# Transformer forward pass with gated mixers, cross-attention and a linear recurrence

A Trainium2 kernel in Tile, and a series of changes to it. Each change is traced through the code, then its result is given.

The kernel runs two layers of mixer, cross-attention and feed-forward over 256 tokens of width 1024, then a last block with attention, a linear recurrence and an MLP. For `mm_a` and `mm_b`, each fp32 operand is split into a rounded F32R part and its remainder, and every product is three TensorE matmuls accumulated in one PSUM group. `Stream` loads weight chunks in a fixed order, splits them, and hands them to `mm_a` (weights stationary) or `mm_b` (activations stationary). TensorE follows the order of the code through `manual_schedule`, while Tile orders the other engines by its semaphores and tile slots. Generators kept in `self.back` and calls kept in `self.due` fill in attention and recurrence tails, advanced by `tick` each time a weight chunk is taken.

## The inputs

The reference program's inputs, by name, type and shape:

~~~text
x: float32 [1, 256, 1024]
mem: float32 [1, 256, 1024]
w_in: float32 [2, 1024, 5632]
b_gate: float32 [2, 3072]
a_sink: float32 [2, 8]
b_q_gain: float32 [2, 64]
b_k_gain: float32 [2, 64]
c_ln_g: float32 [2, 512]
c_ln_b: float32 [2, 512]
c_ws: float32 [2, 4, 128, 128]
c_bs: float32 [2, 4, 128]
w_branch: float32 [2, 3, 512, 1024]
w_mix_out: float32 [2, 1024, 1024]
ln1_g: float32 [2, 1024]
ln1_b: float32 [2, 1024]
x_wq: float32 [2, 1024, 512]
x_wkv: float32 [2, 1024, 1024]
x_wo: float32 [2, 512, 1024]
ln2_g: float32 [2, 1024]
ln2_b: float32 [2, 1024]
f_w_up: float32 [2, 1024, 5632]
f_conv_k: float32 [2, 3, 5632]
f_conv_b: float32 [2, 5632]
f_w_down: float32 [2, 2816, 1024]
ln3_g: float32 [2, 1024]
ln3_b: float32 [2, 1024]
norm_mix_2: float32 [1, 1024]
w_in_2: float32 [1, 1024, 7344]
conv_w_2: float32 [1, 4, 1344]
conv_b_2: float32 [1, 1344]
gate_a_w_2: float32 [1, 4, 336, 336]
gate_a_b_2: float32 [1, 4, 336]
gate_x_w_2: float32 [1, 4, 336, 336]
gate_x_b_2: float32 [1, 4, 336]
lru_lambda_2: float32 [1, 1344]
phi_k_pe_2: float32 [1, 32, 64]
phi_k_w1_2: float32 [1, 2048, 256]
phi_k_w2_2: float32 [1, 256, 64]
phi_v_pe_2: float32 [1, 32, 64]
phi_v_w1_2: float32 [1, 2048, 256]
phi_v_w2_2: float32 [1, 256, 64]
q_norm_2: float32 [1, 64]
kc_norm_2: float32 [1, 64]
ks_norm_2: float32 [1, 64]
kw_norm_2: float32 [1, 64]
rel_bias_2: float32 [32, 16]
proj_a_2: float32 [1, 1344, 1024]
proj_b_2: float32 [1, 1024, 1024]
w_out_2: float32 [1, 1024, 1024]
norm_mlp_2: float32 [1, 1024]
w_mlp_in_2: float32 [1, 1024, 4096]
w_mlp_out_2: float32 [1, 4096, 1024]
~~~

## The kernel

This version passes the check below. Parts that the changes do not touch are left out, as marked.

~~~python
import math
from contextlib import ExitStack
from functools import partial
from itertools import chain
import numpy as np
import concourse.bass as bass
import concourse.tile as tile
from concourse import mybir
from concourse.masks import make_identity
F32 = mybir.dt.float32
F32R = mybir.dt.float32r
I32 = mybir.dt.int32
AF = mybir.ActivationFunctionType
OP = mybir.AluOpType
AX = mybir.AxisListType
S = 256
D = 1024
L1 = 2
DFF = 2816
NFF = DFF // 128
DRNN = 1344
RT = 12
RW = 112
ALPHA = (2 * L1) ** 0.25
LN_EPS = 1e-5
RMS_EPS = 1e-6
NEG = -1e30
MAGIC = 0x5F3759DF
LRU_ORDER = [("u", 0), ("g", 0), ("b", 0), ("u", 1), ("g", 1), ("b", 1), ("u", 2), ("g", 2), ("b", 2), ("u", 3),
             ("g", 3), ("b", 3)]
NSA = (5,) * 4 + (2,) * 12, 4, 2
ATT = (2,) * 8 + (1, 2) * 4, 4, 2
CROSS = (1,) * 4, 2, 1
KV_LAG, KB_LAG, Q_LAG, QB_LAG, GV_LAG = 4, 7, 4, 5, 2
RSTD_LAG = 2
TURN = 2
WARM = 7
DUE = 10
BACK = 20
EARLY = 6, 9, 16, 16
CROSS_LAG = 4, 3
def pack_a(w, nw=128, kw=128, per=8):
    k, n = w.shape
    t = w.reshape(k // kw, kw, n // nw, nw).transpose(2, 0, 1, 3).reshape(-1, kw, nw)
    c = t.shape[0] // per
    return np.ascontiguousarray(t.reshape(c, per, kw, nw).transpose(0, 2, 1, 3).reshape(c, kw, per * nw))
def pack_b(w):
    k, n = w.shape
    t = w.reshape(k // 128, 128, n // 512, 512).transpose(2, 0, 1, 3).reshape(-1, 2, 128, 512)
    return np.ascontiguousarray(t.transpose(0, 2, 1, 3).reshape(-1, 128, 1024))
def feat(v, w=128):
    v = np.asarray(v)
    return np.moveaxis(v.reshape(v.shape[:-1] + (v.shape[-1] // w, w)), -1, 0)
def _bucket(d):
    d = np.maximum(d, 0)
    df = np.maximum(d.astype(np.float32), np.float32(1.0))
    large = 16 + (np.log(df / np.float32(16)) / np.float32(math.log(8.0)) * np.float32(16)).astype(np.int32)
    return np.where(d < 16, d, np.minimum(large, 31))
def layout(x):
    f = {k: np.asarray(v) for k, v in x.items()}
    o = {}
    def rows(a):
        return np.ascontiguousarray(a.reshape(2, 128, -1).transpose(1, 0, 2))
    o["x"] = rows(f["x"][0])
    o["xT"] = np.ascontiguousarray(f["x"][0].T.reshape(8, 128, S).transpose(1, 0, 2))
    o["memT"] = np.ascontiguousarray(f["mem"][0].T.reshape(8, 128, S).transpose(1, 0, 2))
    half = 32
# ... lines 68 to 70 left out
    inv2 = 10000.0 ** (-np.arange(16, dtype=np.float32) * (2.0 / 32))
    row = np.repeat(np.arange(S // 64), 64).astype(np.float32)[:, None] * inv2.astype(np.float32)
    col = np.tile(np.arange(64), S // 64).astype(np.float32)[:, None] * inv2.astype(np.float32)
    tabs = np.stack([np.concatenate([c, c], 1), np.concatenate([-s, s], 1),
                     np.concatenate([np.cos(row), np.cos(row), np.cos(col), np.cos(col)], 1),
                     np.concatenate([-np.sin(row), np.sin(row), -np.sin(col), np.sin(col)], 1)], 1)
    o["rope"] = np.ascontiguousarray(tabs.reshape(2, 128, 4, 64).transpose(1, 2, 0, 3).astype(np.float32))
    p, j = np.arange(128)[:, None], np.arange(256)[None]
    m0 = np.where((j >= 128) & (j - 128 > p), NEG, 0.0)
    m1 = np.where((j < 128) & (j < p), NEG, 0.0)
    o["wmask"] = np.ascontiguousarray(np.stack([m0, m1], 1).astype(np.float32))
    swap = np.arange(64).reshape(2, 2, 16)[:, ::-1].reshape(-1)
    for l in range(L1):
        w = f["w_in"][l]
        o[f"qa{l}"] = pack_b(w[:, :512])
        o[f"kv{l}"] = pack_b(np.concatenate([w[:, 512:768], w[:, 1280:1536]], 1))
        o[f"qb{l}"] = pack_b(w[:, 768:1280])
        o[f"u{l}"] = pack_a(w[:, 1536:2048])
        o[f"v{l}"] = pack_b(w[:, 2048:2560])
        o[f"gate{l}"] = pack_a(w[:, 2560:])
        br = f["w_branch"][l].reshape(3, 4, 128, 4, 2, 128).transpose(0, 3, 2, 4, 1, 5)
        o[f"br{l}"] = np.ascontiguousarray(br.reshape(12, 128, 1024))
        o[f"mix{l}"] = pack_b(f["w_mix_out"][l])
        o[f"wq{l}"] = pack_b(f["x_wq"][l])
        o[f"wk{l}"] = pack_a(f["x_wkv"][l][:, :512])
        o[f"wv{l}"] = pack_b(f["x_wkv"][l][:, 512:])
        o[f"wo{l}"] = pack_b(f["x_wo"][l])
        up = f["f_w_up"][l].reshape(D, 2, NFF, 128).transpose(0, 2, 1, 3).reshape(D, 2 * DFF)
        o[f"upb{l}"], o[f"up{l}"] = pack_b(up[:, :512]), pack_a(up[:, 512:])
        o[f"down{l}"] = pack_b(f["f_w_down"][l])
        o[f"feat{l}"] = np.ascontiguousarray(np.concatenate(
            [feat(f["b_gate"][l]), feat(f["f_conv_b"][l]), feat(f["f_conv_k"][l]).reshape(128, -1)], 1))
        o[f"row{l}"] = np.concatenate(
            [f["a_sink"][l], f["b_q_gain"][l], f["b_q_gain"][l][swap], f["b_k_gain"][l], f["b_k_gain"][l][swap],
             f["c_ln_g"][l], f["c_ln_b"][l], f["c_bs"][l].reshape(-1)])
        o[f"wsT{l}"] = np.ascontiguousarray(f["c_ws"][l].transpose(2, 0, 1))
        for n in (1, 2, 3):
            o[f"ln{n}_{l}"] = np.stack([f[f"ln{n}_g"][l], f[f"ln{n}_b"][l]])
    layout2(f, o)
    return o
def layout2(f, o):
# ... lines 112 to 131 left out
    w2 = np.stack([g["phi_k_w2"], g["phi_v_w2"]])
    o["phi2"] = np.ascontiguousarray(w2.reshape(2, 2, 128, 64).transpose(2, 0, 1, 3))
    pe = [g[n].reshape(16, 2, 64).transpose(1, 2, 0).reshape(128, 16) for n in ("phi_k_pe", "phi_v_pe")]
    two = [np.tile(g[n], 2)[:, None] for n in ("q_norm", "ks_norm", "kw_norm")]
    o["feat2"] = np.ascontiguousarray(np.concatenate(two + pe, 1))
    o["rnn"] = np.ascontiguousarray(np.concatenate(
        [feat(g["conv_w"], RW).reshape(RW, -1)] + [feat(g[n].reshape(-1), RW) for n in
                                                   ("conv_b", "gate_a_b", "gate_x_b", "lru_lambda")], 1))
    o["kcg"] = g["kc_norm"]
    o["nmix"], o["nmlp"] = g["norm_mix"], g["norm_mlp"]
    rb = np.concatenate([f["rel_bias_2"], np.full((1, 16), NEG, np.float32)])
    p = np.arange(128)[:, None]
    dist = 128 + p - np.arange(256)[None]
    idx = np.where(dist >= 0, _bucket(dist), 32)
    o["tbias"] = np.ascontiguousarray(rb[idx].transpose(0, 2, 1))
    dc = p[:, :, None] + 128 * np.arange(2)[None, :, None] - (16 * np.arange(15) + 31)[None, None]
    o["cbias"] = np.ascontiguousarray(rb[np.where(dc >= 0, _bucket(dc), 32)].transpose(0, 1, 3, 2))
    o["cval"] = (p >= 31).astype(np.float32)
class Stream:
    def __init__(self, tc, pool, dram, order, tick, ahead=2, raw=4, parts=4):
        self.tc, self.nc, self.pool, self.dram, self.order = tc, tc.nc, pool, dram, order
        self.after, self.until, self.tick = (), 0, tick
        self.place = {}
        self.ahead, self.raw, self.parts = ahead, raw, parts
        self.whole = ("pkv",)
        self.n = self.loaded = self.split = 0
        self.raws, self.hl = {}, {}
    def load(self, i, piece=None):
        key, c = self.order[i]
        a = self.dram[key][c]
        p, w = a.shape
        if piece is None:
            r = self.pool.tile([128, 1024], F32, name="raw", bufs=self.raw)
            self.nc.sync.dma_start(r[:p, :w], a)
            self.raws[i] = (r, p, w)
        else:
            if not piece:
                r = [self.pool.tile([128, 1024], t, name=n, bufs=b)
# ... lines 170 to 179 left out
    def cut(self, i):
# ... lines 181 to 184 left out
        h, l = self.place.pop(i, None) or [self.pool.tile([128, 1024], F32R, name=f"w{c}", bufs=self.parts)
# ... lines 186 to 191 left out
        self.hl[i] = (h, l)
    def take(self, key, upto=None):
        i = self.n
        assert self.order[i][0] == key, (self.order[i], key)
        upto = upto or i + 1 + self.ahead
        if self.order[min(i + 1, len(self.order) - 1)][0] in self.whole:
            upto = i + 1 + next(n for n, (k, _) in enumerate(self.order[i + 1:], 1) if k not in self.whole)
        while self.split < min(upto, len(self.order)):
            while self.loaded < min(self.split + 1, len(self.order)):
                self.load(self.loaded)
                self.loaded += 1
            self.cut(self.split)
            self.split += 1
        while self.loaded < min(self.split + self.raw - 1, len(self.order)):
            self.load(self.loaded)
            self.loaded += 1
        self.n += 1
        self.tick()
        return self.hl.pop(i)
    def take_last(self, key, places, more):
        n, m = self.n, len(places) + 2
        self.place.update((n + 2 + i, t) for i, t in enumerate(places))
        self.place.update((n + m + 2 + i, t) for i, t in enumerate(more))
        return [self.take(key, n + m + 2 + len(more)) for _ in range(m)]
    def hold(self, after):
        self.after, self.until = after, self.split + 2
class Program:
    def __init__(self, ctx, tc, a, out):
        self.ctx, self.tc, self.nc, self.a, self.out = ctx, tc, tc.nc, a, out
        nc = self.nc
        self.base = ctx.enter_context(tc.tile_pool(name="base", bufs=1))
        self.ps = ctx.enter_context(tc.tile_pool(name="ps", bufs=1, space=bass.MemoryType.PSUM))
        wpool = ctx.enter_context(tc.tile_pool(name="w", bufs=1))
        order = []
        def add(key, lo=0, hi=None):
            n = a[key].shape[0]
            order.extend((key, c) for c in range(lo, n if hi is None else hi))
        for l in range(L1):
            for key in ("kv", "qa", "v", "u", "qb"):
                add(f"{key}{l}")
            for b in (2, 0, 1):
                for n in range(4 * b, 4 * b + 4):
                    add(f"gate{l}", 2 * n, 2 * n + 2)
                    add(f"br{l}", n, n + 1)
            add(f"mix{l}")
            add(f"wq{l}")
            add(f"wk{l}", 2 * l, 4)
            add(f"wv{l}")
            add(f"wo{l}")
            if l == 0:
                add("wk1", 0, 1)
            add(f"upb{l}")
            add(f"up{l}")
            if l == 0:
                add(f"down{l}")
                add("wk1", 1, 2)
            else:
                for c in range(NFF):
                    for q in range(len(EARLY)):
                        if EARLY[q] == c:
                            add("q2", q, q + 1)
                    add(f"down{l}", c, c + 1)
        self.order2(add)
        self.now, self.due, self.back, self.prev = 0, [], [], None
        self.w = Stream(tc, wpool, a, order, self.tick)
        self.ident = self.base.tile([128, 128], F32, name="ident")
        make_identity(nc, self.ident)
        warm = self.sc((128, 128))
        for _ in range(WARM):
            nc.tensor.matmul(warm, self.ident, self.ident, start=True, stop=True)
# ... lines 262 to 277 left out
    def k4(self, shape=(128, 1024)):
        return self.base.tile(list(shape), F32, name="k4", bufs=4)
    def k2(self, shape=(128, 512)):
        return self.base.tile(list(shape), F32, name="k2", bufs=5)
    def mm(self, shape=(128, 512)):
        return self.ps.tile(list(shape), F32, name="mm", bufs=4)
    def pr(self, t):
        return self.k2((128, 2, S) if t else (128, 2, 2, 128))
    def sc(self, shape=(128, 2, S)):
        return self.ps.tile(list(shape), F32, name="sc", bufs=2)
    def tp(self, shape=(128, 4, 128)):
        return self.ps.tile(list(shape), F32, name="tp", bufs=2)
# ... lines 290 to 300 left out
    def later(self, n, fn):
        self.due.append((self.now + n, fn))
    def spawn(self, g):
        if next(g, self) is not self:
            self.back.append(g)
    def wait(self):
        return self.tc.issue_after(self.w.last.ins)
    def settle(self):
        while self.due or self.back:
            self.tick()
    def rstd(self, pool, var, eps, n, scale=1.0):
        nc = self.nc
        shape = list(var.shape)
        v, y, t = (pool.tile(shape, F32, name=f"rs_{c}{n}", bufs=2) for c in "vyt")
        nc.vector.tensor_scalar(v, var, float(scale), float(eps), op0=OP.mult, op1=OP.add)
        nc.vector.tensor_scalar(t.bitcast(I32), v.bitcast(I32), 1, None, op0=OP.logical_shift_right)
        nc.vector.tensor_scalar(y.bitcast(I32), t.bitcast(I32), -1.0, float(MAGIC), op0=OP.mult, op1=OP.add)
        for _ in range(3):
            nc.gpsimd.tensor_mul(t, y, y)
            nc.gpsimd.tensor_mul(t, t, v)
            nc.gpsimd.tensor_scalar(t, t, -0.5, 1.5, op0=OP.mult, op1=OP.add)
            nc.gpsimd.tensor_mul(y, y, t)
        return y
    def split(self, h, l, src):
        self.nc.scalar.copy(h, src)
        self.nc.vector.tensor_sub(l, src, h.bitcast(F32))
    def fm(self):
        return (self.fmp.tile([128, 8, S], F32R, name="fmh", bufs=2),
                self.fmp.tile([128, 8, S], F32R, name="fml", bufs=2))
    def mm_a(self, ps, w, xs, nw=128, kw=128, t0=0, start=True, stop=True):
        wh, wl = w
        xh, xl = xs
        n = len(xh)
        for k in range(n):
            c = slice((t0 + k) * nw, (t0 + k + 1) * nw)
            self.nc.tensor.matmul(ps, wh[:kw, c], xh[k], start=start and k == 0, stop=False)
            self.nc.tensor.matmul(ps, wh[:kw, c], xl[k], start=False, stop=False)
            self.nc.tensor.matmul(ps, wl[:kw, c], xh[k], start=False, stop=stop and k == n - 1)
    def mm_b(self, outs, ws, xs, kt, ts=(0, 1)):
        xh, xl = xs
        k0, k_all = kt
        for t in ts:
            r = slice(t * 128, t * 128 + 128)
            for i, (wh, wl) in enumerate(ws):
                for j in range(2):
                    k = k0 + 2 * i + j
                    c = slice(j * 512, j * 512 + 512)
                    self.nc.tensor.matmul(outs[t], xh[:, k, r], wh[:, c], start=k == 0, stop=False)
                    self.nc.tensor.matmul(outs[t], xh[:, k, r], wl[:, c], start=False, stop=False)
                    self.nc.tensor.matmul(outs[t], xl[:, k, r], wh[:, c], start=False, stop=k == k_all - 1)
    def mm_b_first(self, outs, wt, xs):
        (wh, wl), (xh, xl) = wt, xs
        for k in range(2):
            c = slice(k * 512, k * 512 + 512)
            for xp, wp in ((xh, wh), (xl, wh), (xh, wl)):
                for t in range(2):
                    self.nc.tensor.matmul(outs[t], xp[:, k, t * 128:t * 128 + 128], wp[:, c],
                                          start=k == 0 and xp is xh and wp is wh, stop=False)
    def proj_b(self, key, xs, kn=8):
        outs = [self.mm() for _ in range(2)]
        for i in range(kn // 2):
# ... lines 362 to 406 left out
    def take_early(self, key):
        while self.w.order[self.w.n][0] != key:
            self.early.append(self.w.take(self.w.order[self.w.n][0]))
    def proj_last(self, key, xs, kn, places, more, done):
        w, n = self.w, kn // 2
        m = len(places) + 2
        halves = {}
        def step(c, wt, ts):
            half, i = divmod(c, n)
            if half not in halves:
                halves[half] = [self.mm() for _ in range(2)]
            self.mm_b(halves[half], [wt], xs, (2 * i, kn), ts)
            if i == n - 1:
                for t in ts:
                    done(t, half, halves[half][t])
# ... lines 422 to 426 left out
        for t in range(2):
            for i in range(m):
                step(2 * n - m + i, ws[i], (t,))
            yield
    def q(self, op, *args, **kw):
        with self.tc.issue_after(self.prev.ins) if self.prev else ExitStack():
            self.prev = op(*args, **kw)
    def norm_fm(self, t, sq, scale, eps, first, second):
        nc = self.nc
        sd, v, w, y = (self.sm.tile([128, 1], F32, name=n, bufs=2) for n in ("n_sd", "n_v", "n_w", "n_y"))
# ... lines 437 to 448 left out
    def to_fm(self, t, halves, dst):
# ... lines 450 to 452 left out
        for src in halves:
            tp = self.tp()
            for k in range(4):
                nc.tensor.transpose(tp[:, k], src[:, k * 128:k * 128 + 128], self.ident)
            tps.append(tp)
        with self.tc.high_priority():
            for half in range(2):
                ks = slice(half * 4, half * 4 + 4)
                a = nc.scalar.copy(dst[0][:, ks, ts], tps[half])
        yield
        with self.tc.high_priority():
            for half in range(2):
                ks = slice(half * 4, half * 4 + 4)
                v = nc.vector.tensor_sub(dst[1][:, ks, ts], tps[half], dst[0][:, ks, ts].bitcast(F32))
        self.w.hold((a, v))
        yield
    def rooms(self, tiles):
        return [[t.rearrange("p k t -> p (k t)")[:, i * 1024:i * 1024 + 1024] for t in tiles] for i in range(2)]
    def finish(self, wkey, xs, kn, add, norm, key, lead=None, more=0, room=None, second=()):
        with self.tc.tile_pool(name="last", bufs=1) as pool:
            places = [[pool.tile([128, 1024], F32R, name=f"w{c}{i}") for c in "hl"] for i in range(2 + more)]
            behind = self.rooms(self.fm())
            if room:
                places += self.rooms(room)
            if lead:
                behind.append([self.base.tile([128, 1024], F32R, name="k4", bufs=4) for _ in range(2)])
            self.early = []
            if second:
                self.w.place.update(zip((self.w.order.index((key, c)) for c in range(4)), behind + second))
                behind = ()
            product = self.proj_last(wkey, xs, kn, places, behind, add)
            halves = []
            for t in range(2):
                next(product)
                with self.tc.high_priority():
                    halves.append(norm(t))
            dst = self.fm()
            parts = [self.to_fm(t, halves[t], dst) for t in range(2)]
            lead = lead or iter(())
            next(lead, None)
            next(parts[0])
            next(lead, None)
            next(parts[0])
            first = self.proj_first(key, dst)
            next(first)
            next(first)
            if second:
                rest = self.proj_second(key, dst, 2)
                next(rest)
            next(parts[1])
            next(first)
            next(parts[1])
            for outs in first:
                pass
            if second:
                self.query_norm(outs, 0)
                outs = next(rest)
        return dst, outs
    def add_ln(self, x, key, xs, wkey, kn, nkey, then=None, **kw):
# ... lines 512 to 515 left out
        ss, sq = (self.sm.tile([128, 2, 2], F32, name=f"ln_{n}", bufs=2) for n in ("s", "q"))
        m0, mu, d = (self.sm.tile([128, 2, 1], F32, name=f"ln_{n}", bufs=2) for n in ("m0", "mu", "d"))
        def add(t, half, out):
# ... lines 519 to 523 left out
            nc.scalar.activation(self.k2(), x[:, t, c], AF.Square, bias=m0[:, t], accum_out=sq[:, t, half:half + 1])
        def norm(t):
            def first(c):
                self.q(nc.vector.scalar_tensor_tensor, x[:, t, c], x[:, t, c], mu[:, t], lnp[0][:, c], op0=OP.subtract,
                       op1=OP.mult)
            def second(r, c):
                self.q(nc.vector.scalar_tensor_tensor, x[:, t, c], x[:, t, c], r, lnp[1][:, c], op0=OP.mult,
                       op1=OP.add)
                return x[:, t, c]
# ... lines 533 to 558 left out
    def scores(self, s, q, k):
        self.nc.tensor.matmul(s, q, k[0], start=True, stop=False)
        self.nc.tensor.matmul(s, q, k[1], start=False, stop=True)
    def softmax(self, s, scale, sink=None, mask=None):
        nc, pool = self.nc, self.att
        m, su, nm = (pool.tile([128, 2], F32, name=f"sm_{c}", bufs=4) for c in "msn")
        pr = pool.tile([128, 2, S], F32, name="pr", bufs=2)
# ... lines 566 to 589 left out
    def probs_t(self, pr, pt, t):
        tp = self.tp()
        for j in range(2):
            for k in range(2):
                self.nc.tensor.transpose(tp[:, 2 * j + k], pr[:, j, k * 128:k * 128 + 128], self.ident)
        self.nc.scalar.copy(pt[:, :, :, t * 128:t * 128 + 128].rearrange("p j k q -> p (j k) q"), tp)
# ... lines 596 to 649 left out
    def head_norm(self, ps, nh, pool, put, dup=False):
        nc = self.nc
        ss = pool.tile([128, 2, 8], F32, name="hn_ss", bufs=2)
# ... lines 653 to 674 left out
    def mixer(self, l, x, xs, outs):
        nc, tc, w, a = self.nc, self.tc, self.w, self.a
        with ExitStack() as st:
            pool = st.enter_context(tc.tile_pool(name=f"mix{l}", bufs=1))
            row = a[f"row{l}"]
            rowp = pool.tile([128, 264], F32, name="rowp")
            nc.sync.dma_start(rowp, row[None, :264].to_broadcast([128, 264]))
            hb = pool.tile([128, 24], F32, name="hb")
            macc = pool.tile([128, 8, S], F32, name="macc")
            o = {i: (pool.tile([128, 4, S], F32R, name="oh", bufs=2), pool.tile([128, 4, S], F32R, name="ol", bufs=2))
                 for i in (2, 0, 1)}
            with tc.tile_pool(name=f"att{l}", bufs=1) as att:
                self.att = att
                room = [self.fmp.tile([128, 2048], F32, name=f"room{c}", tag=f"fm{c}", bufs=2) for c in "hl"]
                self.mixer_parts(l, x, xs, outs, att, rowp, hb, macc, o, room)
                self.branch(l, 2, xs, pool, hb, macc, o)
                if l == 0:
                    self.spawn(self.load_mem())
                self.branch(l, 0, xs, pool, hb, macc, o)
                merged = self.fm()
                self.branch(l, 1, xs, pool, hb, macc, o, merged)
            return self.add_ln(x, f"ln1_{l}", merged, f"mix{l}", 8, f"wq{l}", more=2)
    def mixer_parts(self, l, x, xs, outs, att, rowp, hb, macc, o, room):
        nc, w, a = self.nc, self.w, self.a
        q = [[att.tile([128, 4, S], F32R, name=f"q{j}", bufs=2) for j in range(2)] for _ in range(2)]
        kz = [[att.tile([128, 2, S], F32R, name=f"k{j}", bufs=2) for j in range(2)] for _ in range(2)]
        va, vb = (att.tile([128, 2, 128], F32, name="v", bufs=2) for _ in range(2))
        tabs = att.tile([128, 4, 2, 64], F32, name="btab")
# ... lines 703 to 718 left out
        def rope_k(t, k, tabs, w, kz, n):
            c = 1024 + 512 * t + (256 if w == 16 else 0)
            kd = room[0][:, c:c + 256].rearrange("p (g a d) -> p g a d", a=2, d=64)
            self.rope_mul(kd, k, tabs, 2, w, att, dup=True)
            self.later(n, partial(put_k, kd, kz, t))
# ... lines 724 to 754 left out
        def norm_v(outs):
            cst = att.tile([128, 2, 6], F32, name="cst")
            cmv = att.tile([128, 2, 2], F32, name="cmv")
# ... lines 758 to 793 left out
    def branch(self, l, b, xs, pool, hb, macc, o, merged=None):
        nc, w = self.nc, self.w
        ob = ([o[b][0][:, k] for k in range(4)], [o[b][1][:, k] for k in range(4)])
        for np_ in range(4):
            g = pool.tile([128, 2, S], F32, name="gates", bufs=2)
            for i in range(2):
                n = b * 8 + 2 * np_ + i
                ps = self.mm((128, S))
                self.mm_a(ps, w.take(f"gate{l}"), self.fmk(xs))
                nc.scalar.activation(g[:, i], ps, AF.Tanh, bias=hb[:, n:n + 1], scale=0.5)
            wt = w.take(f"br{l}")
            while len(self.whole[b]) < 4:
                self.tick()
            ns = slice(2 * np_, 2 * np_ + 2)
            m = macc[:, ns]
            if b == 1 and not np_:
                ps = [self.mm((128, S)) for _ in range(2)]
                for lo, hi in ((0, 3), (3, 4)):
                    for n in range(2):
                        self.mm_a(ps[n], wt, [part[lo:hi] for part in ob], t0=4 * n + lo, start=lo == 0, stop=lo > 0)
                parts = [(g[:, n], ps[n]) for n in range(2)]
            else:
                ps = self.mm((128, 2, S))
                for n in range(2):
                    self.mm_a(ps[:, n], wt, ob, t0=4 * n)
                parts = [(g, ps)]
            for gp, pp in parts:
                nc.vector.scalar_tensor_tensor(m if b == 2 else gp, gp, 1.0, pp, op0=OP.add, op1=OP.mult)
            if b != 2:
                nc.vector.tensor_add(m, m, g)
            if merged is not None:
                nc.scalar.mul(merged[0][:, ns], m, 0.5)
                nc.vector.scalar_tensor_tensor(merged[1][:, ns], m, 0.5, merged[0][:, ns].bitcast(F32),
                                               op0=OP.mult, op1=OP.subtract)
    def fmk(self, xs):
        return [xs[0][:, k] for k in range(8)], [xs[1][:, k] for k in range(8)]
# ... lines 830 to 837 left out
    def cross(self, l, x, outs):
        nc, tc, w = self.nc, self.tc, self.w
        with ExitStack() as st:
            pool = st.enter_context(tc.tile_pool(name=f"cr{l}", bufs=1))
            self.att = st.enter_context(tc.tile_pool(name=f"cra{l}", bufs=1))
            kt = self.kt
            qt = pool.tile([128, 4, S], F32, name="qt")
            v = pool.tile([128, 2, 512], F32, name="v")
            o = (pool.tile([128, 4, S], F32R, name="oh"), pool.tile([128, 4, S], F32R, name="ol"))
# ... lines 847 to 863 left out
            def unit(p, t):
                return (partial(scores, p, t), lambda: self.probs_t(at[p, t], pts[p], t), None)
# ... lines 866 to 880 left out
    def ffn(self, l, x, xs, outs):
# ... lines 882 to 884 left out
        with ExitStack() as st:
            pool = st.enter_context(tc.tile_pool(name=f"ff{l}", bufs=1))
            ah = pool.tile([128, NFF, S], F32R, name="ah")
            al = pool.tile([128, NFF, S], F32R, name="al")
# ... lines 889 to 896 left out
            def gate(y, j):
                nc.scalar.activation(y[:, 0], y[:, 0], AF.Gelu)
                nc.vector.tensor_mul(y[:, 0], y[:, 0], y[:, 1])
                self.split(ah[:, j], al[:, j], y[:, 0])
            def both(j, ps):
                y = self.k2((128, 2, S))
                for i in range(2):
                    conv(y, j, i, ps[:, i])
                gate(y, j)
            self.turn(outs, TURN, both)
            for j in range(2, NFF):
                y = self.k2((128, 2, S))
                for i in range(2):
                    ps = self.mm((128, S))
                    self.mm_a(ps, w.take(f"up{l}"), self.fmk(xs))
                    conv(y, j, i, ps)
                gate(y, j)
            if l + 1 < L1:
                return self.add_ln(x, f"ln3_{l}", (ah, al), f"down{l}", NFF, f"kv{l + 1}",
                                   lead=self.mem_keys(1, 1))
            return self.add_ln(x, f"ln3_{l}", (ah, al), f"down{l}", NFF, "q2", self.rms(x, "nmix")[1], room=self.mem,
                               second=self.rooms((ah, al)))
    def run(self):
        nc, tc, a, ctx = self.nc, self.tc, self.a, self.ctx
        base = self.base
        self.fmp = ctx.enter_context(tc.tile_pool(name="fm", bufs=1))
        self.sm = ctx.enter_context(tc.tile_pool(name="sm", bufs=1))
        x = base.tile([128, 2, D], F32, name="x")
        xs = self.fm()
        self.fb = ExitStack()
        fb = self.fb.enter_context(tc.tile_pool(name="fb", bufs=1))
        for i in range(2):
            self.load_fm(a["xT"], xs, i, 1)
            self.w.load(0, i)
        for i in range(1, 4):
            self.load_fm(a["xT"], xs, 2 * i)
            self.w.load(i)
            self.w.loaded += 1
        self.rope = fb.tile([128, 4, 2, 64], F32, name="rope")
        nc.sync.dma_start(self.rope, a["rope"])
        self.wmask = fb.tile([128, 2, S], F32, name="wmask")
        self.featp = []
        for l in range(L1):
            t = fb.tile([128, 200], F32, name=f"featp{l}")
            nc.sync.dma_start(t, a[f"feat{l}"])
            self.featp.append(t)
        self.kt = fb.tile([128, 4, S], F32, name="kt")
        self.mem = (fb.tile([128, 8, S], F32R, name="memh"), fb.tile([128, 8, S], F32R, name="meml"))
        outs = None
        for l in range(L1):
            xs, outs = self.mixer(l, x, xs, outs)
            xs, outs = self.cross(l, x, outs)
            xs, outs = self.ffn(l, x, xs, outs)
        self.fb.close()
        self.block2(x, xs, outs)
    def rms(self, x, key):
# ... lines 953 to 955 left out
        ss = self.sm.tile([128, 2, 2], F32, name="rn_ss", bufs=2)
        def add(t, half, out=None):
            c = slice(half * 512, half * 512 + 512)
            if out is not None:
                nc.vector.tensor_add(x[:, t, c], x[:, t, c], out)
            nc.scalar.activation(self.k2(), x[:, t, c], AF.Square, accum_out=ss[:, t, half:half + 1])
        def norm(t):
            xn = self.k4()
            def first(c):
                self.q(nc.vector.tensor_mul, xn[:, c], x[:, t, c], g[:, c])
            def second(r, c):
                self.q(nc.vector.tensor_scalar, xn[:, c], xn[:, c], r, None, op0=OP.mult)
                return xn[:, c]
            return self.norm_fm(t, ss[:, t], 1.0 / D, (RMS_EPS, None), first, second)
        def alone(t):
            for half in range(2):
                add(t, half)
            return norm(t)
        return add, alone if key == "nmix" else norm
    def load_mem(self):
        for k in range(0, 8, 2):
            self.load_fm(self.a["memT"], self.mem, k)
            yield
            yield
    def load_fm(self, src, dst, k, n=2):
        r = self.k2()[:, :n * S]
        self.nc.sync.dma_start(r, src[:, k:k + n].rearrange("p k t -> p (k t)"))
        self.split(*(d[:, k:k + n].rearrange("p k t -> p (k t)") for d in dst), r)
    def phi_steps(self, zts, w2, kc, vcz, kcg):
# ... lines 985 to 1014 left out
        ss = self.sm.tile([60, 1], F32, name="kc_ss")
# ... lines 1016 to 1037 left out
    def lru_rate(self, rp, cl, pool):
        nc = self.nc
        lam = rp[:, 7 * RT:]
        z, q_, sr = (pool.tile([RW, RT], F32, name=f"sp{i}") for i in range(3))
# ... lines 1042 to 1055 left out
    def lru_steps(self, xs, ya, pool, prm):
        nc, w = self.nc, self.w
        cw, cb, ba, bx, cl = prm
        xcs = {}
        for kind, b in LRU_ORDER:
            if kind == "u":
                xc = xcs[b] = pool.tile([RW, 3, S], F32, name="xc", bufs=2)
                for i in range(3):
                    n = 3 * b + i
                    ps = self.mm((128, S))
                    self.mm_a(ps[:RW], w.take("ur"), self.fmk(xs), nw=RW)
                    nc.scalar.activation(xc[:, i], ps[:RW], AF.Identity, bias=cb[:, n:n + 1],
                                         scale=cw[:, 3 * RT + n:3 * RT + n + 1])
                    for s in (1, 2, 3):
                        nc.vector.scalar_tensor_tensor(xc[:, i, s:], ps[:RW, :S - s],
                                                       cw[:, (3 - s) * RT + n:(3 - s) * RT + n + 1], xc[:, i, s:],
                                                       op0=OP.mult, op1=OP.add)
                    yield
                xh = pool.tile([RW, 3, S], F32R, name="xch", bufs=1)
                xl = pool.tile([RW, 3, S], F32R, name="xcl", bufs=1)
                self.split(xh, xl, xc)
                continue
            if kind == "g":
                ug = self.yp.tile([RW, 3, S], F32, name="ug", tag=f"yah{b}", bufs=1)
                for i in range(3):
                    ps = self.mm((128, S))
                    self.mm_a(ps[:RW], w.take("ug"), self.fmk(xs), nw=RW)
                    e = self.k2((RW, S))
                    nc.scalar.activation(e, ps[:RW], AF.Square, scale=math.sqrt(0.044715))
                    nc.vector.scalar_tensor_tensor(e, e, 1.0, ps[:RW], op0=OP.add, op1=OP.mult)
                    nc.scalar.activation(e, e, AF.Tanh, scale=math.sqrt(2 / math.pi))
                    nc.vector.scalar_tensor_tensor(ug[:, i], e, 1.0, ps[:RW], op0=OP.add, op1=OP.mult)
                    yield
                continue
            xc = xcs.pop(b)
            ri = []
            for key, bias in (("lga", ba), ("lgx", bx)):
                wt = w.take(key)
                r = pool.tile([RW, 3, S], F32, name=key, bufs=1)
                for n in range(3):
                    ps = self.mm((128, S))
                    self.mm_a(ps[:RW], wt, ([xh[:, k] for k in range(3)], [xl[:, k] for k in range(3)]),
                              nw=RW, kw=RW, t0=3 * n)
                    nc.scalar.activation(r[:, n], ps[:RW], AF.Tanh, bias=bias[:, 3 * b + n:3 * b + n + 1], scale=0.5)
                ri.append(r)
                yield
            self.back.append(self.lru_tail(pool, b, *ri, xc, ug, cl, ya))
    def lru_tail(self, pool, b, tr, ti, xc, ug, cl, ya):
        nc = self.nc
        al = self.yp.tile([RW, 3, S], F32, name="al", tag=f"yal{b}", bufs=1)
        for n in range(3):
            c = cl[:, 3 * b + n:3 * b + n + 1]
            nc.scalar.activation(al[:, n], tr[:, n], AF.Exp, bias=c, scale=c)
        nc.vector.scalar_tensor_tensor(ti, ti, 1.0, xc, op0=OP.add, op1=OP.mult)
        yield
        for n in range(3):
            c = cl[:, 3 * b + n:3 * b + n + 1]
            nc.scalar.activation(tr[:, n], tr[:, n], AF.Tanh, bias=c, scale=c)
        nc.scalar.activation(xc, al, AF.Square)
        nc.vector.scalar_tensor_tensor(tr, xc, 1.0, tr, op0=OP.add, op1=OP.mult)
        yield
        nc.scalar.activation(tr, tr, AF.Sqrt, scale=-1.0)
# ... lines 1118 to 1124 left out
        h, l = (self.yp.tile([RW, 3, S], F32R, name=f"ya{c}", tag=f"ya{c}{b}", bufs=1) for c in "hl")
        self.split(h, l, tr)
        ya.append((h, l))
    def nsa_units(self, qt, ks, v, vcz, gt, pcs, yb):
# ... lines 1129 to 1131 left out
        def scores(i, t, at):
            h, pr = 2 * i, i % 2
            tb, tcb = at["tb"], at["tcb"]
            if t == 0:
                at["pts"] = [self.k4((128, 2, 2, S)) for _ in range(2)]
                at["pct"] = self.sm.tile([128, S], F32, name="pct", bufs=2)
            ts = slice(t * 128, t * 128 + 128)
            m = self.sm.tile([128, 3, 2], F32, name="nm", bufs=3)
            su = self.sm.tile([128, 3, 2], F32, name="ns", bufs=3)
# ... lines 1141 to 1216 left out
        for g in range(4):
            tb = self.tbp.tile([128, 4, S], F32, name="tb", bufs=1)
            nc.sync.dma_start(tb, self.a["tbias"][:, 4 * g:4 * g + 4])
            tcb = self.sm.tile([128, 2, 4, 15], F32, name="tcb", bufs=2)
# ... lines 1221 to 1226 left out
    def query_norm(self, outs, half):
        self.spawn(self.head_norm([out.rearrange("p (h d) -> p h d", d=64) for out in outs], 8, self.sm,
                                  lambda t, qn: self.put_q(half, t, qn)))
    def block2(self, x, xs, outs):
        nc, tc, w, a = self.nc, self.tc, self.w, self.a
        with ExitStack() as st:
            pool = st.enter_context(tc.tile_pool(name="n2", bufs=1))
            fp = pool.tile([128, 3 + 32], F32, name="fp2")
            nc.sync.dma_start(fp, a["feat2"])
            rp = pool.tile([RW, 8 * RT], F32, name="rp2")
            nc.sync.dma_start(rp, a["rnn"])
            w2 = pool.tile([128, 2, 2, 64], F32, name="w2")
            nc.sync.dma_start(w2, a["phi2"])
            kcg = pool.tile([60, 64], F32, name="kcg")
            nc.sync.dma_start(kcg, a["kcg"][None].to_broadcast([60, 64]))
            cval = pool.tile([128, 1], F32, name="cval")
            nc.sync.dma_start(cval, a["cval"])
            qt = [pool.tile([128, 8, S], F32R, name=f"qt{j}") for j in range(2)]
            ks = [pool.tile([128, 4, 528], F32R, name=f"ks{j}") for j in range(2)]
            vcz = pool.tile([128, 4, 128], F32, name="vcz")
# ... lines 1247 to 1249 left out
            pcs = [pool.tile([128, 2, 64], F32, name=f"pc{i}") for i in range(3)]
            for z in pcs:
                nc.gpsimd.memset(z, 0.0)
            v = pool.tile([128, 2, 512], F32, name="v")
            gt = pool.tile([128, 2, 3, 16], F32, name="gt")
            cl = pool.tile([RW, RT], F32, name="cl")
            def rate():
                with self.wait():
                    self.lru_rate(rp, cl, pool)
            self.later(5, rate)
            gq = pool.tile([128, 1], F32, name="gq")
            with self.wait():
                nc.vector.tensor_scalar(gq, fp[:, 0:1], 0.125, None, op0=OP.mult)
            def put_q(half, t, qn):
                self.later(2, partial(self.heads_t, qn.rearrange("p h d -> p (h d)"), t, qt, 4 * half, gq))
            self.put_q = put_q
            self.query_norm(outs, 1)
            outs = self.proj_b("k2", xs)
            def put_k(kn, t, i):
                tp = self.tp()
                for g in range(4):
# ... lines 1271 to 1274 left out
                nc.vector.scalar_tensor_tensor(kl, tp, fp[:, 1 + i:2 + i], kh.bitcast(F32), op0=OP.mult,
                                               op1=OP.subtract)
            def put_ks(t, kn):
                for i in range(2):
                    self.later(2 + i, partial(put_k, kn, t, i))
# ... lines 1280 to 1318 left out
            self.tbp = st.enter_context(tc.tile_pool(name="tbp", bufs=1))
            self.back.append(self.attend(self.nsa_units(qt, ks, v, vcz, gt, pcs, yb), *NSA))
            with tc.tile_pool(name="lru", bufs=1) as lp:
                prm = rp[:, :4 * RT], rp[:, 4 * RT:5 * RT], rp[:, 5 * RT:6 * RT], rp[:, 6 * RT:7 * RT], cl
                for i, _ in enumerate(self.lru_steps(xs, ya, lp, prm)):
                    if i < 8:
                        next(phi)
                    elif i == 8:
                        self.back.append(phi)
                for g in self.back:
                    if g.gi_code.co_name == "lru_tail":
# ... lines 1330 to 1332 left out
            gpool = gst.enter_context(tc.tile_pool(name="g2", bufs=1))
            macc = gpool.tile([128, 8, S], F32, name="macc2")
            gb = gpool.tile([128, 8, S], F32, name="gb")
            for n in range(8):
                ps = self.mm((128, S))
                self.mm_a(ps, w.take("ga"), self.fmk(xs))
                nc.scalar.activation(macc[:, n], ps, AF.Tanh, scale=0.5)
            for n in range(8):
                ps = self.mm((128, S))
                for c in range(2):
                    yk = [[ya[k // 3][i][:, k % 3] for k in range(6 * c, 6 * c + 6)] for i in range(2)]
                    self.mm_a(ps, w.take("pa"), yk, kw=RW, start=c == 0, stop=c == 1)
                nc.vector.scalar_tensor_tensor(macc[:, n], macc[:, n], 1.0, ps, op0=OP.add, op1=OP.mult)
            for n in range(8):
                ps = self.mm((128, S))
                self.mm_a(ps, w.take("gb"), self.fmk(xs))
                nc.scalar.activation(gb[:, n], ps, AF.Tanh, scale=0.5)
            self.settle()
            for n in range(8):
                m, gn = macc[:, n], gb[:, n]
                ps = self.mm((128, S))
                self.mm_a(ps, w.take("pb"), self.fmk(yb))
                nc.vector.scalar_tensor_tensor(gn, gn, 1.0, ps, op0=OP.add, op1=OP.mult)
                nc.vector.tensor_add(m, m, gn)
                if n == 0:
                    merged = (pool.tile([128, 8, S], F32R, name="mgh", tag="qt0"),
                              pool.tile([128, 8, S], F32R, name="mgl", tag="qt1"))
# ... lines 1360 to 1364 left out
        with tc.tile_pool(name="mlp", bufs=1) as pool:
            zh = pool.tile([128, 32, S], F32R, name="zh")
            zl = pool.tile([128, 32, S], F32R, name="zl")
            def square(j, ps):
                y = self.k2((128, 2, S))
                nc.scalar.activation(y, ps, AF.Relu)
                nc.vector.tensor_mul(y, y, y)
                self.split(zh[:, 2 * j:2 * j + 2], zl[:, 2 * j:2 * j + 2], y)
# ... lines 1373 to 1378 left out
            def write(t, c, out):
                y = self.k2()[:, :c.stop - c.start]
                nc.vector.tensor_add(y, x[:, t, c], out)
                nc.sync.dma_start(self.out[t * 128:t * 128 + 128, c], y)
# ... lines 1383 to 1394 left out
def build(tc, a, out):
    with ExitStack() as ctx:
        ctx.enter_context(tc.manual_schedule(engines={mybir.EngineType.PE}))
        Program(ctx, tc, a, out).run()
def kernel(**inputs):
# ... lines 1400 to 1403 left out
    for name, v in layout(inputs).items():
        v = np.ascontiguousarray(v)
        arrays[f"in_{name}_dram"] = v
        aps[name] = nc.dram_tensor(f"in_{name}_dram", v.shape, mybir.dt.from_np(v.dtype), kind="ExternalInput").ap()
    out = nc.dram_tensor("out_0_dram", (S, D), F32, kind="ExternalOutput").ap()
# ... lines 1409 to 1413 left out
~~~

## The check

Each version is built for the chip and then run in the instruction-level simulator with its race detector on. The run must end, and the outputs must be finite and agree with the reference within bounds. A version can fail by a data race (a PSUM bank conflict among them), a semaphore race, a deadlock, NaN or inf, wrong values, a read of memory that it has not written, or a refusal by the build. The simulator fills memory that was never written with NaN and refuses most reads of bytes that still belong to an earlier tile. Tile gives a tile its slot at its first write; tiles of one tag take their slots in the order in which the code first writes them, while other ready work may be reordered; a deadlock over slots is found when the kernel is built.

## Change 1, to the kernel above

This one passes the check and is taken as given; a later change starts from it.

~~~diff
--- before.py
+++ after.py
@@ -39,11 +39,16 @@
 BACK = 20
 EARLY = 6, 9, 16, 16
 CROSS_LAG = 4, 3
+GAP = 16
 def pack_a(w, nw=128, kw=128, per=8):
     k, n = w.shape
     t = w.reshape(k // kw, kw, n // nw, nw).transpose(2, 0, 1, 3).reshape(-1, kw, nw)
-    c = t.shape[0] // per
-    return np.ascontiguousarray(t.reshape(c, per, kw, nw).transpose(0, 2, 1, 3).reshape(c, kw, per * nw))
+    return twine(t.reshape(-1, per, kw, nw))
+def twine(t):
+    c, per, kw, nw = t.shape
+    m = per // 2 * 2
+    two = t[:, :m].reshape(c, m // 2, 2, kw, nw).transpose(0, 3, 1, 4, 2).reshape(c, kw, m * nw)
+    return np.ascontiguousarray(np.concatenate([two, t[:, m:].transpose(0, 2, 1, 3).reshape(c, kw, -1)], 2))
 def pack_b(w):
     k, n = w.shape
     t = w.reshape(k // 128, 128, n // 512, 512).transpose(2, 0, 1, 3).reshape(-1, 2, 128, 512)
@@ -88,8 +93,8 @@
         o[f"u{l}"] = pack_a(w[:, 1536:2048])
         o[f"v{l}"] = pack_b(w[:, 2048:2560])
         o[f"gate{l}"] = pack_a(w[:, 2560:])
-        br = f["w_branch"][l].reshape(3, 4, 128, 4, 2, 128).transpose(0, 3, 2, 4, 1, 5)
-        o[f"br{l}"] = np.ascontiguousarray(br.reshape(12, 128, 1024))
+        br = f["w_branch"][l].reshape(3, 4, 128, 4, 2, 128).transpose(0, 3, 4, 1, 2, 5)
+        o[f"br{l}"] = twine(br.reshape(12, 8, 128, 128))
         o[f"mix{l}"] = pack_b(f["w_mix_out"][l])
         o[f"wq{l}"] = pack_b(f["x_wq"][l])
         o[f"wk{l}"] = pack_a(f["x_wkv"][l][:, :512])
@@ -147,6 +152,9 @@
     dc = p[:, :, None] + 128 * np.arange(2)[None, :, None] - (16 * np.arange(15) + 31)[None, None]
     o["cbias"] = np.ascontiguousarray(rb[np.where(dc >= 0, _bucket(dc), 32)].transpose(0, 1, 3, 2))
     o["cval"] = (p >= 31).astype(np.float32)
+def backwards(t):
+    (row, p), (_, n) = t.ap
+    return bass.AP(tensor=t.tensor, offset=t.offset + n - 1, ap=[[row, p], [-1, n]])
 class Stream:
     def __init__(self, tc, pool, dram, order, tick, ahead=2, raw=4, parts=4):
         self.tc, self.nc, self.pool, self.dram, self.order = tc, tc.nc, pool, dram, order
@@ -325,14 +333,18 @@
         self.nc.scalar.copy(h, src)
         self.nc.vector.tensor_sub(l, src, h.bitcast(F32))
     def fm(self):
-        return (self.fmp.tile([128, 8, S], F32R, name="fmh", bufs=2),
-                self.fmp.tile([128, 8, S], F32R, name="fml", bufs=2))
-    def mm_a(self, ps, w, xs, nw=128, kw=128, t0=0, start=True, stop=True):
+        tiles = [self.fmp.tile([128, 8 * S + GAP], F32R, name=f"fm{c}", bufs=2) for c in "hl"]
+        return tuple(t[:, :8 * S].rearrange("p (k t) -> p k t", t=S) for t in tiles)
+    def mm_a(self, ps, w, xs, nw=128, kw=128, t0=0, start=True, stop=True, per=8):
         wh, wl = w
         xh, xl = xs
         n = len(xh)
+        ps, xh, xl = backwards(ps), [backwards(x) for x in xh], [backwards(x) for x in xl]
         for k in range(n):
-            c = slice((t0 + k) * nw, (t0 + k + 1) * nw)
+            t = t0 + k
+            c = slice(t * nw, t * nw + nw)
+            if t < per // 2 * 2:
+                c = bass.DynSlice(t // 2 * 2 * nw + t % 2, nw, step=2)
             self.nc.tensor.matmul(ps, wh[:kw, c], xh[k], start=start and k == 0, stop=False)
             self.nc.tensor.matmul(ps, wh[:kw, c], xl[k], start=False, stop=False)
             self.nc.tensor.matmul(ps, wl[:kw, c], xh[k], start=False, stop=stop and k == n - 1)
@@ -1095,7 +1107,7 @@
                 for n in range(3):
                     ps = self.mm((128, S))
                     self.mm_a(ps[:RW], wt, ([xh[:, k] for k in range(3)], [xl[:, k] for k in range(3)]),
-                              nw=RW, kw=RW, t0=3 * n)
+                              nw=RW, kw=RW, t0=3 * n, per=9)
                     nc.scalar.activation(r[:, n], ps[:RW], AF.Tanh, bias=bias[:, 3 * b + n:3 * b + n + 1], scale=0.5)
                 ri.append(r)
                 yield
@@ -1341,7 +1353,7 @@
                 ps = self.mm((128, S))
                 for c in range(2):
                     yk = [[ya[k // 3][i][:, k % 3] for k in range(6 * c, 6 * c + 6)] for i in range(2)]
-                    self.mm_a(ps, w.take("pa"), yk, kw=RW, start=c == 0, stop=c == 1)
+                    self.mm_a(ps, w.take("pa"), yk, kw=RW, start=c == 0, stop=c == 1, per=6)
                 nc.vector.scalar_tensor_tensor(macc[:, n], macc[:, n], 1.0, ps, op0=OP.add, op1=OP.mult)
             for n in range(8):
                 ps = self.mm((128, S))
~~~

## Change 2, on top of change 1

~~~diff
--- before.py
+++ after.py
@@ -339,12 +339,8 @@
         wh, wl = w
         xh, xl = xs
         n = len(xh)
-        ps, xh, xl = backwards(ps), [backwards(x) for x in xh], [backwards(x) for x in xl]
         for k in range(n):
-            t = t0 + k
-            c = slice(t * nw, t * nw + nw)
-            if t < per // 2 * 2:
-                c = bass.DynSlice(t // 2 * 2 * nw + t % 2, nw, step=2)
+            c = slice((t0 + k) * nw, (t0 + k + 1) * nw)
             self.nc.tensor.matmul(ps, wh[:kw, c], xh[k], start=start and k == 0, stop=False)
             self.nc.tensor.matmul(ps, wh[:kw, c], xl[k], start=False, stop=False)
             self.nc.tensor.matmul(ps, wl[:kw, c], xh[k], start=False, stop=stop and k == n - 1)
@@ -697,7 +693,8 @@
                  for i in (2, 0, 1)}
             with tc.tile_pool(name=f"att{l}", bufs=1) as att:
                 self.att = att
-                room = [self.fmp.tile([128, 2048], F32, name=f"room{c}", tag=f"fm{c}", bufs=2) for c in "hl"]
+                room = [self.fmp.tile([128, 8 * S + GAP], F32, name=f"room{c}", tag=f"fm{c}", bufs=2)[:, :8 * S]
+                        for c in "hl"]
                 self.mixer_parts(l, x, xs, outs, att, rowp, hb, macc, o, room)
                 self.branch(l, 2, xs, pool, hb, macc, o)
                 if l == 0:
@@ -931,8 +928,11 @@
     def run(self):
         nc, tc, a, ctx = self.nc, self.tc, self.a, self.ctx
         base = self.base
+        gap = ctx.enter_context(tc.tile_pool(name="gap", bufs=1)).tile([128, GAP], F32, name="gap")
+        nc.gpsimd.memset(gap, 0.0)
         self.fmp = ctx.enter_context(tc.tile_pool(name="fm", bufs=1))
         self.sm = ctx.enter_context(tc.tile_pool(name="sm", bufs=1))
+        nc.gpsimd.memset(self.sm.tile([128, GAP // 2], F32, name="gap2"), 0.0)
         x = base.tile([128, 2, D], F32, name="x")
         xs = self.fm()
         self.fb = ExitStack()
~~~

The change gives `mm_a` contiguous weight slices and forward operands, pads `room` to the `fm` tile size, and adds the memset tiles `gap` and `gap2`. Two things are to be checked: whether the slice `c` of `wh` and `wl` holds weight tile `t0 + k` as `twine` lays it out, and whether `room`, cut to `8 * S` columns, still covers every access through it.

`pack_a` in the version it starts from still returns `twine(...)`, and `br` is twined too. With eight tiles of 128 columns, chunk column 2j + s holds column j of tile s for the first pair. The new line `c = slice((t0 + k) * nw, (t0 + k + 1) * nw)` gives columns 0 to 127 for tile 0: columns 0 to 63 of tiles 0 and 1, alternating. For `gate`, tiles 0 and 1 are input blocks 0 and 1 of one output block. Output row 1 therefore multiplies `xh[0]` by weights meant for `xh[1]`, and for output feature 0. Slice 1 holds columns 64 to 127 of the same two tiles, so no later term repairs the sum. All three matmuls of each k read through `c`.

`room` keeps 2048 of its 2064 columns, as many as it had before the change; the largest `c` in `rope_k` is 1024 + 512 + 256 = 1792, ending at 2048, so that access fits. `gap` and `gap2` are only zeroed. Nothing races and nothing is unwritten: the gates, branches and up-projections are finite mixtures of the wrong weights, and the output departs from the reference.

Verdict: it gives wrong values.

Result: the version gave wrong values.

~~~text
output 0 (1, 256, 1024): relative error 1.322e+00 (under 2e-2 is asked for); farthest at (0, 85, 432): 6.945943832397461 for -4.569787979125977
~~~

## Change 3, to the kernel above

~~~diff
--- before.py
+++ after.py
@@ -1059,7 +1059,7 @@
         xcs = {}
         for kind, b in LRU_ORDER:
             if kind == "u":
-                xc = xcs[b] = pool.tile([RW, 3, S], F32, name="xc", bufs=2)
+                xc = xcs[b] = pool.tile([RW, 3, S], F32, name=f"xc{b % 2}", bufs=1)
                 for i in range(3):
                     n = 3 * b + i
                     ps = self.mm((128, S))
~~~

The change replaces the two-buffer tag `xc` in `lru_steps` with two single-buffer tags, `xc0` and `xc1`, chosen by the parity of `b`. Two things are to be checked: whether `lru_tail` for block `b - 2` can finish with its `xc` before block `b` must write the same slot, and whether `xc0` and `xc1` share no tag with another tile of the pool and fit in it.

`LRU_ORDER` runs u, g, b for blocks 0 to 3, so block 2 is the first to want a used `xc`. In block 0's `lru_tail`, `nc.scalar.activation(xc, al, AF.Square)` writes `xc`, the next instruction reads it into `tr`, and `nc.scalar.activation(tr, tr, AF.Sqrt, scale=-1.0)` follows on that result. `tr` is block 0's `lga` tile, and `lga` has `bufs=1`: block 1's `lga`, written in the step before block 2's u, must already wait for that `Sqrt`, hence for the read of `xc`. Tail 1 needs block 1's `lga`, so those accesses of block 0's `xc` come first under the shared tag as well. The parity tag asks for that same slot. No circle forms, since tail 0's `tr`, `ti`, `xc` and `ug` were filled by block 0's own steps, before block 2.

Beside `xc0` and `xc1`, `lru_steps` names `xch`, `xcl`, `lga` and `lgx` in this pool, six different strings. Each `xc` tile takes 3 · 256 · 4 = 3072 bytes a partition; two single slots need 6144, exactly what `bufs=2` needed. `b % 2` gives 0, 1, 0, 1, so neighbouring blocks never share a slot.

Verdict: it passes the check.

Result: the version passed the check.

## Change 4, to the kernel above

~~~diff
--- before.py
+++ after.py
@@ -42,8 +42,12 @@
 def pack_a(w, nw=128, kw=128, per=8):
     k, n = w.shape
     t = w.reshape(k // kw, kw, n // nw, nw).transpose(2, 0, 1, 3).reshape(-1, kw, nw)
-    c = t.shape[0] // per
-    return np.ascontiguousarray(t.reshape(c, per, kw, nw).transpose(0, 2, 1, 3).reshape(c, kw, per * nw))
+    return twine(t.reshape(-1, per, kw, nw))
+def twine(t):
+    c, per, kw, nw = t.shape
+    m = per // 2 * 2
+    two = t[:, :m].reshape(c, m // 2, 2, kw, nw).transpose(0, 3, 1, 4, 2).reshape(c, kw, m * nw)
+    return np.ascontiguousarray(np.concatenate([two, t[:, m:].transpose(0, 2, 1, 3).reshape(c, kw, -1)], 2))
 def pack_b(w):
     k, n = w.shape
     t = w.reshape(k // 128, 128, n // 512, 512).transpose(2, 0, 1, 3).reshape(-1, 2, 128, 512)
~~~

The change makes `pack_a` return its weight tiles through a new function `twine`, which interleaves the columns of each pair of tiles. Two things are to be checked: whether the slice `c` that `mm_a` takes of `wh` and `wl` holds the columns of weight tile `t0 + k`, and whether `twine` keeps the shape `(c, kw, per * nw)` for odd `per` as well as even.

`twine` transposes each pair so that the tile parity is the innermost axis: chunk column 2j + s holds column j of tile s. `mm_a` still takes `c = slice((t0 + k) * nw, (t0 + k + 1) * nw)`. For a `gate` chunk, nw is 128 and tiles 0 and 1 are input blocks 0 and 1 of one output block. Slice 0 covers columns 0 to 127, which are columns 0 to 63 of both tiles in turn; slice 1 holds their columns 64 to 127. The matmul of k = 0 thus pairs `xh[0]` with weights of input block 1 in every odd output row, and k = 1 pairs `xh[1]` with tile 0's column 64 in row 0, where tile 1's column 0 belongs.

On shape, nine tiles give `m = 8`: 8 · nw interleaved columns plus a tail of nw, 9 · nw in all. For eight, the tail has zero columns and the width is 8 · nw. Loads, splits and slices therefore all fit, and no build rule or race is met. The `gate` and `up` products, among others, are finite sums over misplaced weights, so the output disagrees with the reference.

Verdict: it gives wrong values.

Result: the version gave wrong values.

~~~text
output 0 (1, 256, 1024): relative error 1.300e+00 (under 2e-2 is asked for); farthest at (0, 247, 433): -2.9521307945251465 for 6.660735130310059
~~~
